# A change to a kernel

A Trainium2 kernel in raw Bass. Each change is traced through the code before it is run; then its result is given, and at the end why.

## The inputs

From the reference program:

~~~python
D_MODEL = 1024
BATCH = 1
SEQ = 512
DEPTH = 2
DEC_BATCH = 8
DEC_SEQ = 4
PAST_LEN = 2048
PAGE_SIZE = 128
F32 = jnp.float32
BRANCH_WIDTH = D_MODEL // 2
N_BRANCH = 4
A_HEAD_DIM = 64
A_HEADS = BRANCH_WIDTH // A_HEAD_DIM
A_KV_HEADS = A_HEADS // 2
IDX_HEADS = 8
IDX_DIM = 64
TOPK_MAX = 256
Q_BLOCK = 128
R_HEADS = 4
R_DK = BRANCH_WIDTH // R_HEADS
R_DV = BRANCH_WIDTH // R_HEADS
R_CHUNK = 128
ROPE_BASE = 10000.0
H_HEADS = 4
H_DK = 128
H_DV = BRANCH_WIDTH // H_HEADS
H_CHUNK = 64
MIN_FORGET = 1e-30
M_HEAD_DIM = 64
M_HEADS = BRANCH_WIDTH // M_HEAD_DIM
M_INNER = M_HEADS * M_HEAD_DIM
M_GROUPS = 2
M_STATE = 128
M_CONV = 4
M_CHUNK = 128
M_CONV_DIM = M_INNER + 2 * M_GROUPS * M_STATE
D_FF = -(-8 * D_MODEL // (3 * 256)) * 256
RMS_EPS = 1e-6
GN_EPS = 1e-6
MASK_VALUE = -1e30
SPLIT_POINTS = tuple(sum(SPLIT_SIZES[:i + 1]) for i in range(len(SPLIT_SIZES) - 1))
D_IN = sum(SPLIT_SIZES)
kernel_name = 'hybrid_dsa_retnet_hgrn2_mamba2_step'
~~~

## The kernel

This version passes the check below. Parts that the changes do not touch are left out, as marked.

~~~python
from contextlib import ExitStack
import numpy as np
import concourse.bass as bass
from concourse import mybir
ALU = mybir.AluOpType
ACT = mybir.ActivationFunctionType
F32 = mybir.dt.float32
I32 = mybir.dt.int32
AX = mybir.AxisListType.X
P = 128
DM = 1024
SEQ = 512
# ... lines 13 to 42 left out
AN = 17840
# ... lines 44 to 61 left out
    sums, masks = [], [np.eye(P)]
    for lv in range(7):
        w = 1 << lv
        block = i // (2 * w)
        right = (i // w) % 2 == 1
        ref = block * 2 * w + w - 1
        s = np.where(right[None, :], (k > ref[None, :]) & (k <= n), (k > n) & (k <= ref[None, :]))
        sums.append(s)
        masks.append((block[:, None] == block[None, :]) & ~right[:, None] & right[None, :])
    put("lv_sum", np.stack(sums, 1))
    put("lv_mask", np.stack([sum(m[:, j * 32:j * 32 + 32] for j in range(4)) for m in masks[:6]], 1))
    put("lns", np.full((P, 1), np.log(P ** -0.5)))
    lg = np.log1p(-np.exp2(-5.0 - np.arange(4)))
    sc = 128 ** -0.5
    put("rdec", np.stack([np.where(k <= n, np.exp(-g * (k + 1.0)) * sc, 0.0) for g in lg], 1))
    put("rq", np.exp(lg[None] * (i[:, None] + 1.0)))
    put("rk", np.exp(lg[None] * (127.0 - i[:, None])) * sc)
    ts = t % TS
    put("rdec_s", np.stack([np.where((t[:, None] <= t[None, :]) & same, np.exp(-g * (ts[:, None] + 1.0)) * sc, 0.0)
                            for g in lg], 1))
    put("rq_s", np.exp(lg[None] * (ts[:, None] + 1.0)))
    put("rk_s", np.exp(lg[None] * (TS - 1.0 - ts[:, None])) * sc)
    freq = (np.float32(10000.0) ** (-np.arange(64, dtype=np.float32) / np.float32(64))).astype(np.float32)
    pos = np.zeros((P, 5), np.float32)
    for tt in range(4):
        pos[:, tt] = tt * P + i
    pos[:NS, 4] = PAST + ts
    ang = (pos[:, :, None] * freq[None, None]).astype(np.float32).astype(np.float64)
    put("cos", np.cos(ang))
    put("sin", np.sin(ang))
    put("neg", np.where(n <= k, 0.0, NEG))
    put("neg_s", np.where((t[None, :] <= t[:, None]) & same, 0.0, NEG))
    put("eps", np.full((P, 1), EPS))
    rep = np.zeros((NS, 2, 4, 8, TS))
    for b in range(NB):
        for tq in range(TS):
            rep[b * TS + tq, b // 4, b % 4, :, tq] = 1
    put("rep", rep)
    r = np.arange(P)
    wsel = np.zeros((P, 2, NB, TS))
    for g in range(2):
        wsel[r, g, 4 * g + r // 32, r % TS] = 1
    put("wsel", wsel)
    put("sum4", r[:, None] % NS == t[None])
    put("block", r[:, None] % 32)
    put("rk_ht", np.stack([np.exp(g * (TS - 1.0 - ts)) * sc for g in lg]).reshape(P, 1))
    put("hsel", (r[:, None] // TS) % 8 == np.arange(8)[None])
    return c.astype(np.float32)
HALF = T // 2
LN_EXP = "natural_log_exp_and_others"
LAYER_SEMS = ("proj_ready", "taken_act", "taken_dve", "weights_in0", "weights_in1", "dve_step", "act_step",
              "merged", "spilled0", "spilled1", "spilled2", "spilled3", "h_ready", "next_tile_in", "ret_stored", "hgrn_stored", "ssm_stored", "x_saved", "x_back", "x_left_back", "q_in",
              "pe_left", "act_left", "dve_left", "pool_left", "sp_left")
ENGINES = ("pe", "act", "dve", "pool", "sp")
def trunk(nc, inp, out):
    es = ExitStack()
    with es:
        sems, stage_sems, stage_stack, group = {}, {}, [None], [None]
        group_sems = {}
        def S(name):
            if name in LAYER_SEMS:
                if name not in sems:
                    sems[name] = es.enter_context(nc.semaphore(name))
                return sems[name]
            if group[0] is not None:
                own, lent = group_sems[group[0]], group_sems.get({"d": "a", "f": "b"}.get(group[0]), {})
                if name not in own:
                    own[name] = list(lent.values())[len(own)] if len(own) < len(lent) else es.enter_context(nc.semaphore(name))
                return own[name]
            if name not in stage_sems:
                stage_sems[name] = stage_stack[0].enter_context(nc.semaphore(name))
            return stage_sems[name]
        def part(run, *args):
            with ExitStack() as stack:
                stage_stack[0] = stack
                run(*args)
                with nc.Block() as block:
                    @block.sync
                    def _(sp):
                        for sem in stage_sems.values():
# ... lines 142 to 149 stand in the diff
            def scalar(self, program):
                self.run["act"] = program
            def vector(self, program):
                self.run["dve"] = program
            def gpsimd(self, program):
                self.run["pool"] = program
            def sync(self, program):
                self.run["sp"] = program
            def __enter__(self):
                parts.append(self)
# ... lines 160 to 175 stand in the diff
                group[0] = None
        parts = []
        def sb(name, n):
            return es.enter_context(nc.sbuf_tensor(name, [P, n], F32))
        def bc(ap, axis, n):
            u = ap.unsqueeze(axis)
            shape = list(u.shape)
            shape[axis] = n
            return u.broadcast_to(shape)
        xT_ = sb("xT", KC * T)
        hT_ = sb("hT", KC * T)
        brT_ = sb("branchT", 16 * T)
        ring_ = sb("ring", 2 * KC * 512)
        cst = sb("cst", NCONST)
        lbt = sb("lb_both", 2 * 512)
        par = sb("layer_params", 2112)
        rows_at = es.enter_context(nc.sbuf_tensor("rows_at", [P, NB * 4], I32))
        stage = sb("stage", 4 * 512)
        dt = sb("dt", 5 * 8)[:, :].rearrange("p (t h) -> p t h", t=5)
        arena = sb("arena", AN)
        spill = nc.dram_tensor("spill", [9, T, 512], F32).ap()
        spill_x = nc.dram_tensor("spill_x", [DM, T], F32).ap()
        spill_q = nc.dram_tensor("spill_q", [512, T], F32).ap()
        saved_x = nc.dram_tensor("saved_x", [DM, T], F32).ap().rearrange("(c p) t -> p c t", p=P)
        ps = [es.enter_context(nc.psum_tensor(f"ps{i}", [P, 512], F32)) for i in range(8)]
        xT = xT_[:, :].rearrange("p (c t) -> p c t", c=KC)
        hT = hT_[:, :].rearrange("p (c t) -> p c t", c=KC)
        brT = brT_[:, :].rearrange("p (c t) -> p c t", c=16)
        slot = [ring_[:, i * 4096:(i + 1) * 4096] for i in range(2)]
        def K(name):
            return cst[:, C[name][0]:C[name][0] + C[name][1]]
        ident, ones, tri, after = K("ident"), K("ones"), K("tri"), K("after")
        eps = K("eps")
        sg = arena[:, AN - 4 * T:AN].rearrange("p (c t) -> p c t", c=4)
        gates = (sg, xT[:, 4:8, :])
        merge_tmp = arena[:, AN - 5 * T:AN - 4 * T].rearrange("p (i t) -> p i t", i=2)
        mg = arena[:, AN - 13 * T:AN - 5 * T].rearrange("p (c t) -> p c t", c=8)
        ANB = AN - 13 * T
        class Arena:
            def __init__(self, t, at=0, end=None):
                self.t, self.at, self.end = t, at, end
            def take(self, *dims):
                n = int(np.prod(dims))
                a = self.t[:, self.at:self.at + n]
                self.at += n
                assert self.end is None or self.at <= self.end, self.at
                if len(dims) == 1:
                    return a
                names = "abcd"[:len(dims)]
                return a.rearrange(f"p ({' '.join(names)}) -> p {' '.join(names)}",
                                   **{x: d for x, d in zip(names, dims)})
        pa = Arena(par, 0, 2112)
        g1, g2 = pa.take(KC), pa.take(KC)
        gq, gk = pa.take(64), pa.take(64)
        ghg, dtb, alog, dskip = pa.take(128), pa.take(8), pa.take(8), pa.take(8)
        gssm = pa.take(512)
        cw, cb = pa.take(4, 8), pa.take(8)
        lb, oml = pa.take(512), pa.take(512)
        class Chain:
            def __init__(self, name):
                self.sem, self.n = S(name), 0
            def link(self, eng, ins):
                ins.then_inc(self.sem, 1)
                self.n += 1
                eng.wait_ge(self.sem, self.n)
        vch, ach = Chain("dve_step"), Chain("act_step")
        jobs = [("aq", A_Q, 512), ("akv", A_K, 512), ("iq", A_IQ, 512), ("ikiw", A_IK, 80)]
        jobs += [(f"r{i}", R_Q + 512 * i, 512) for i in range(3)] + [("c2", C_Q + 1024, 512), ("r3", R_Q + 1536, 512)]
        jobs += [("c0", C_Q, 512), ("c3", C_Q + 1536, 512), ("z", M_Z, 512), ("c1", C_Q + 512, 512)]
        jobs += [("xbc0", M_X, 512), ("xbc1", M_X + 512, 512)]
        for n in range(4):
            for db in range(2):
                if n == 0 and db == 0:
                    jobs += [("gate00", GATES, 512)]
                n2, d2 = n + db, 1 - db
                if n2 < 4:
                    jobs += [(f"gate{n2}{d2}", GATES + n2 * DM + d2 * 512, 512)]
                jobs += [(f"wb{n}{db}", (n, db), 512)]
        jobs += [(f"wo{db}", db, 512) for db in range(2)]
        jobs += [(f"gu{i}", i, 512) for i in range(11)]
# ... lines 256 to 469 left out
        def fill_to(who, eng, upto):
            if who == "pe":
                for x in range(done["pe"], upto):
                    k = max(i for i in range(len(table)) if starts[i] <= x)
                    product(eng, k, x - starts[k])
# ... lines 475 to 477 left out
            take_to(who, eng, k - 1)
        def take_to(who, eng, upto):
            for k in range(done[who], upto):
                if who == "act" and table[k][0][:4] == "gate" and table[k][5] == "act":
                    last = [i for i in range(k) if table[i][5] == "dve" and
                            table[i][0][3:] == table[k][0][5:]]
                    if last:
                        eng.wait_ge(S("taken_dve"), taken_by(last[-1])[1])
                (take_act if who == "act" else take_dve)(eng, k)
            done[who] = max(done[who], upto)
        def finish_to(who, eng, name):
            if who == "pe":
                fill_to("pe", eng, starts[END[name]])
            else:
                take_to(who, eng, END[name])
        class Share:
            def __init__(self, last, weights):
                self.a = {w: starts_at[0] for w in ("pe", "act", "dve")}
                self.a0, self.b = starts_at[0], starts[END[last]]
                self.cum = np.cumsum(weights) / np.sum(weights)
                self.p = {"pe": 0, "act": 0, "dve": 0}
                self.last = last
                starts_at[0] = self.b
            def point(self, who, eng):
                x = self.a0 + int(round((self.b - self.a0) * self.cum[self.p[who]]))
                self.p[who] += 1
                fill_to(who, eng, x)
            def end(self, who, eng):
                assert self.p[who] in (0, len(self.cum)) or who == "dve", (who, self.p[who], len(self.cum))
                finish_to(who, eng, self.last)
        starts_at = [0]
        def prologue():
            ar = Arena(arena, 0, AN)
# ... lines 511 to 584 left out
        def rms_act(act, nth):
            act.preload_act_table_set("natural_log")
            act.wait_ge(S(f"sq_summed{nth}"), 1)
            act.activation(rstd[:, 0:HALF], ps[0][:, 0:HALF], ACT.Ln, bias=eps, scale=1.0 / DM)
            ach.link(act, act.activation(rstd[:, HALF:T], ps[1][:, 0:HALF], ACT.Ln, bias=eps, scale=1.0 / DM))
            act.activation(rstd, rstd, ACT.Exp, scale=-0.5).then_inc(S(f"rstd_ready{nth}"), 1)
# ... lines 591 to 606 left out
        def stage_a(l):
            lay = bass.ds(l, 1)
            ar = Arena(arena, 0, AN)
# ... lines 610 to 621 left out
            tmp = Arena(brT_, 4 * T, 16 * T).take(5, 512)
            kdup = ar.take(5, 4, 2, 64)
            ssq, ssk = ar.take(5 * 8), ar.take(5 * 4)
            with Part("a_norm", "a", 0) as a_norm:
# ... lines 626 to 654 left out
            with Part("a_turn", "a", 1) as a_turn:
# ... lines 656 to 688 left out
                def _(pe):
                    share_t.point("pe", pe)
                    a_turn.enter("pe", pe)
# ... lines 692 to 728 left out
            ar = Arena(arena, keep + 4 * T, AN)
# ... lines 730 to 739 left out
            with Part("a_attend", "a", 2) as a_attend:
# ... lines 741 to 744 left out
                def _(pe):
                    share.point("pe", pe)
                    a_attend.enter("pe", pe)
# ... lines 748 to 803 left out
                            act.wait_ge(S("idx_logits"), n + 1)
                            if n >= 2:
                                act.wait_ge(S("idx_summed"), n - 1)
                            act.activation(R[:, n % 2, 0:L], ps[h % 4][:, 0:L], ACT.Relu, scale=0.125).then_inc(S("idx_relu"), 1)
                            if h % 2:
                                share.point("act", act)
                        share.point("act", act)
                        def probs(h):
                            n = i * 8 + h
                            act.wait_ge(S("att_max"), n + 1)
                            if n >= 2:
                                act.wait_ge(S("probT_ready"), n - 1)
                            act.activation(Pr[:, n % 2, 0:L], St[:, n % 2, 0:L], ACT.Exp, bias=mx[:, n % 2, 0:1],
                                           accum_out=sm[:, n % 2, 0:1]).then_inc(S("att_probs"), 1)
                        def take_turned(h):
                            n = i * 8 + h
                            act.wait_ge(S("probT_ready"), n + 1)
                            if n >= 2:
                                act.wait_ge(S("att_values"), n // 2)
                            act.activation(PT[:, n % 2, 0:L], ps[2 + n % 2][:, 0:L], ACT.Copy).then_inc(S("probT_taken"), 1)
                        probs(0)
                        for hp in range(4):
                            probs(2 * hp + 1)
                            share.point("act", act)
                            take_turned(2 * hp)
                            share.point("act", act)
                            if hp < 3:
                                probs(2 * hp + 2)
                            take_turned(2 * hp + 1)
                            share.point("act", act)
                        act.wait_ge(S("att_values"), 4 * i + 4)
                        act.activation(brT[:, 0:4, i * P:i * P + P], ps[4 + i % 2][:, :].rearrange("p (c t) -> p c t", c=4), ACT.Copy).then_inc(S("att_out_taken"), 1)
                    share.end("act", act)
                @a_attend.vector
                def _(dve):
                    for i in range(NT):
                        L = (i + 1) * P
                        dve.wait_ge(S("idx_relu"), i * 8 + 1)
                        vch.link(dve, dve.memset(score[:, 0:L], 0.0))
                        for h in range(8):
                            n = i * 8 + h
                            dve.wait_ge(S("idx_relu"), n + 1)
                            ins = dve.scalar_tensor_tensor(score[:, 0:L], R[:, n % 2, 0:L], iwn[:, i, h:h + 1],
                                                           score[:, 0:L], ALU.mult, ALU.add)
                            ins.then_inc(S("idx_summed"), 1)
                            dve.wait_ge(S("idx_summed"), n + 1)
                        vch.link(dve, dve.tensor_tensor(score[:, L - P:L], score[:, L - P:L], K("neg"), ALU.add))
                        topk(dve, score[:, 0:L], work[:, 0:L], bias[:, 0:L], m8, TOPK_P if L > TOPK_P else L)
                        vch.link(dve, dve.tensor_tensor(bias[:, L - P:L], bias[:, L - P:L], K("neg"), ALU.add))
                        for h in range(9):
                            n = i * 8 + h
                            if h < 8:
                                dve.wait_ge(S("att_scores"), n + 1)
                                if n >= 2:
                                    dve.wait_ge(S("att_probs"), n - 1)
                                dve.scalar_tensor_tensor(St[:, n % 2, 0:L], ps[n % 2][:, 0:L], 0.125, bias[:, 0:L],
                                                         ALU.mult, ALU.add).then_inc(S("att_biased"), 1)
                                dve.wait_ge(S("att_biased"), n + 1)
                                dve.tensor_reduce(mx[:, n % 2, 0:1], St[:, n % 2, 0:L], AX, ALU.max, negate=True).then_inc(S("att_max"), 1)
                            if h >= 1:
                                dve.wait_ge(S("att_probs"), n)
                                vch.link(dve, dve.reciprocal(sm[:, (n - 1) % 2, 1:2], sm[:, (n - 1) % 2, 0:1]))
                                pr = Pr[:, (n - 1) % 2, 0:L]
                                dve.tensor_scalar(pr, pr, sm[:, (n - 1) % 2, 1:2], None, ALU.mult).then_inc(S("att_normed"), 1)
            stage_a_sample(l, idx_at, keep, vn, kTs, iwn, qT, ikT, iqT)
        def topk(dve, score, work, bias, m8, k):
            if k >= score.shape[1]:
                vch.link(dve, dve.memset(bias, 0.0))
                return
            for r in range(k // 8):
                src = score if r == 0 else work
                m = m8[0:score.shape[0], r % 2, :]
                vch.link(dve, dve.max(m, src))
                vch.link(dve, dve.match_replace(work, m, src, TAKEN))
            vch.link(dve, dve.tensor_scalar(bias, work, TAKEN, NEG, ALU.not_equal, ALU.mult))
        def stage_a_sample(l, idx_at, keep, vn, kTs, iwn, qT, ikT, iqT):
            ar = Arena(arena, keep, AN)
            score = ar.take(LK)
            St = ar.take(2, LK)
            keep2 = ar.at
            ba = Arena(brT_, 4 * T, 16 * T)
            qz = ba.take(2, 8, 8, 4)
            iqz = ba.take(2, 8, 8, 4)
            kx = ar.take(4, 2, 4, 64)
            ikc = ar.take(2, 2, 512)
            R = ar.take(2, 512)
            WS = ar.take(2, NS)
            w8, wcol = ar.take(2, 8), ar.take(2)
            m8 = ba.take(2, 8)
            KT = ba.take(4, 2, 512)
            ba2 = Arena(brT_, 4 * T + 1040, 16 * T)
            Os = ba2.take(NB, 256)
            mx, sm = ba.take(2), ba.take(4)
            pages = [ba.take(4, 256)]
            ia = Arena(arena, idx_at, keep)
            pages += [ia.take(4, 256) for _ in range(2)]
            ar = Arena(arena, keep2, AN)
            pages += [ar.take(4, 256) for _ in range(3)]
            PT = ar.take(17, P)
            n_rows = DEPTH * inp["cache_k"].shape[1] * 32
            def gather(pool, dst, name, b, c, sem):
                src = inp[name].rearrange("l n (k x) g d -> (l n k) (x g d)" if name != "cache_kidx" else "l n (k x) d -> (l n k) (x d)", x=4)
                at = bass.IndirectOffsetOnAxis(ap=rows_at[:, b * 4 + c:b * 4 + c + 1], axis=0)
                pool.indirect_dma_start(dst, None, src, at, bounds_check=n_rows - 1).then_inc(S(sem), 16)
            steps = [(c, g, pr) for c in range(4) for g in range(2) for pr in range(2)]
            def k_at(q):
                return 4 * (q // 16) + q % 4, q % 16 // 4
# ... lines 911 to 917 stand in the diff
                @a_sample.gpsimd
                def _(pool):
                    def load_kidx(s):
                        c, g, pr = steps[s]
                        for x in range(2):
                            gather(pool, kx[:, s % 4, x].rearrange("p x d -> p (x d)"), "cache_kidx", 4 * g + 2 * pr + x, c, f"kidx_in{s % 4}{x}")
# ... lines 924 to 934 stand in the diff
                    for q in range(1, 64):
                        if 6 <= q < 38:
                            pool.wait_ge(S("k_turned"), 2 * (q - 6) + 2)
                        elif q >= 38:
                            pool.wait_ge(S("v_used"), q - 37)
                        load_page(q)
                    for x in range(8):
                        pool.wait_ge(S(f"kidx_in{x // 2}{x % 2}"), 16 * 4)
                    for x in range(6):
                        pool.wait_ge(S(f"page_in{x}"), 16 * len(range(x, 64, 6)))
                    pool.dma_reset()
                @a_sample.tensor
                def _(pe):
                    share.point("pe", pe)
                    a_sample.enter("pe", pe)
                    for g in range(2):
                        mm = pe.matmul(ps[4][:, g * 8:g * 8 + 8], K("rep")[0:NS, g * P:g * P + P], iwn[0:NS, 4, :])
                    mm.then_inc(S("w_spread"), 1)
                    def turn_kidx(s):
                        for x in range(2):
                            pe.wait_ge(S(f"kidx_in{s % 4}{x}"), 16 * (s // 4 + 1))
                        if s >= 2:
                            pe.wait_ge(S("ikc_ready"), s - 1)
                        for x in range(2):
                            for y in range(2):
                                src = kx[:, s % 4, x, 2 * y:2 * y + 2].rearrange("p z d -> p (z d)")
                                mm = pe.transpose(ps[s % 2][:, x * 256 + y * P:x * 256 + y * P + P], src, ident)
                        mm.then_inc(S("kidx_turned"), 1)
                    def weigh(u, w):
                        c, g = u // 2, u % 2
                        pe.wait_ge(S("sidx_relu"), u + 1)
                        if g == 0 and c >= 2:
                            pe.wait_ge(S("sidx_taken"), c - 1)
                        pe.matmul(ps[4 + c % 2][0:NS, 0:w], WS[:, g, :], R[:, u % 2, 0:w], start=(g == 0), stop=(g == 1)).then_inc(S("sidx_weighed"), 1)
                    turn_kidx(0)
                    for u in range(10):
                        c, g = u // 2, u % 2
                        w = 512 if c < 4 else NS
                        if c < 4:
                            for pr in range(2):
                                s = 2 * u + pr
                                if s + 1 < len(steps):
                                    turn_kidx(s + 1)
                                share.point("pe", pe)
                            pe.wait_ge(S("ikc_ready"), 2 * u + 2)
                        if u == 0:
                            pe.wait_ge(S("iq_padded"), 1)
                            pe.wait_ge(S("wsel_ready"), 1)
                        if u >= 2:
                            pe.wait_ge(S("sidx_relu"), u - 1)
                        for z in range(2 if c < 4 else 1):
                            for bb in range(4):
                                keys = ikc[:, u % 2, bb // 2, bb % 2 * 256:bb % 2 * 256 + 256] if c < 4 else ikT[:, SEQ:T]
                                mm = pe.matmul(ps[2 + u % 2][bb * 32:bb * 32 + 32, z * 256:z * 256 + min(w, 256)],
                                               iqz[:, z, 4 * g + bb].rearrange("p h t -> p (h t)"), keys)
                        mm.then_inc(S("sidx_logits"), 1)
                        if u >= 1:
                            weigh(u - 1, 512 if u < 9 else NS)
                    weigh(9, NS)
                    def turn_keys(q):
                        pe.wait_ge(S(f"page_in{q % 6}"), 16 * (q // 6 + 1))
                        for j in range(2):
                            if q:
                                pe.wait_ge(S("kt_ready"), 2 * q + j - 1)
                            for x in range(4):
                                mm = pe.transpose(ps[j][:, x * P:x * P + P], pages[q % 6][:, x, j * P:j * P + P], ident)
                            mm.then_inc(S("k_turned"), 1)
                    pe.wait_ge(S("ikc_ready"), 16)
                    pe.wait_ge(S("q_padded"), 1)
                    pe.wait_ge(S("sidx_taken"), 5)
                    for u in range(10):
                        g, c = u // 5, u % 5
                        w = 512 if c < 4 else NS
                        if c < 4:
                            for bb in range(4):
                                turn_keys(g * 16 + c * 4 + bb)
                                share.point("pe", pe)
                            pe.wait_ge(S("kt_ready"), 2 * (g * 16 + c * 4 + 4))
                        if u >= 2:
                            pe.wait_ge(S("sa_taken"), u - 1)
# ... lines 1015 to 1065 left out
                @a_sample.scalar
                def _(act):
                    share.point("act", act)
                    for u in range(10):
                        c = u // 2
                        w = 512 if c < 4 else NS
                        if c < 4:
                            for pr in range(2):
                                s = 2 * u + pr
                                act.wait_ge(S("kidx_turned"), s + 1)
# ... lines 1076 to 1121 left out
                @a_sample.vector
# ... lines 1123 to 1175 left out
        def stage_retention(l):
            lay = bass.ds(l, 1)
            ar = Arena(arena, 0, ANB)
# ... lines 1179 to 1185 left out
            sc = Arena(brT_, 8 * T, 16 * T)
# ... lines 1187 to 1195 left out
            with Part("retention", "b", 4) as retention:
                @retention.tensor
                def _(pe):
# ... lines 1199 to 1206 left out
                    retention.enter("pe", pe)
# ... lines 1208 to 1395 left out
        def stage_hgrn(l):
            lay = bass.ds(l, 1)
            ar = Arena(arena, 0, ANB)
# ... lines 1399 to 1408 left out
            st = Arena(stage, 0, 4 * 512)
# ... lines 1410 to 1412 left out
            E = (Arena(brT_, 0, 4 * T).take(2, 8, P), Arena(brT_, 12 * T, 16 * T).take(2, 8, P))
# ... lines 1414 to 1416 left out
            Es = Arena(brT_, 0, 4 * T).take(416)
            Ez = Es[:, 0:384].rearrange("p (h s t) -> p h s t", h=4, s=3)
            dec = Es[:, 384:416].rearrange("p (h b) -> p b h", h=4)
            sa = Arena(brT_, 12 * T, 16 * T)
# ... lines 1421 to 1431 left out
            with Part("hgrn", "c", 5) as hgrn:
# ... lines 1433 to 1450 left out
                def _(pe):
# ... lines 1452 to 1520 left out
                    hgrn.enter("pe", pe)
# ... lines 1522 to 1827 left out
        def stage_ssm(l):
            lay = bass.ds(l, 1)
            ar = Arena(arena, 0, ANB)
# ... lines 1831 to 1833 left out
            raw = Arena(brT_, 0, 8 * T).take(8, SEQ + 3)
            ar = Arena(arena, 2 * 4 * 512 + NB * 4 * P + 4 * P, ANB)
            raws = ar.take(8, NB, 7)
            xs_in = ar.take(8, NS)
            cv = Arena(brT_, 12 * T, 16 * T)
# ... lines 1839 to 1845 left out
            with Part("conv", "d", 6) as conv:
# ... lines 1847 to 1903 left out
                def _(pe):
                    share_c.point("pe", pe)
                    conv.enter("pe", pe)
# ... lines 1907 to 1928 left out
                def _(sp):
# ... lines 1930 to 1938 left out
                    S0 = arena[:, 2 * 4 * 512:2 * 4 * 512 + NB * 4 * P].rearrange("p (b h e) -> p (b h) e", b=NB, h=4)
# ... lines 1940 to 1944 left out
            ar = Arena(arena, keep, ANB)
            z = ar.take(2, 512)
            h0 = Arena(brT_, 0, 8 * T).take(NB, 4, P)
# ... lines 1948 to 1968 left out
            with Part("scan", "d", 7) as scan:
# ... lines 1970 to 1999 left out
                def _(pe):
# ... lines 2001 to 2010 left out
                    scan.enter("pe", pe)
# ... lines 2012 to 2219 left out
        def stage_ff(l):
            ff = Arena(arena, 0, AN - 4 * T).take(FC, T)
            ff_end = FC * T
            rest = Arena(arena, ff_end, AN - 4 * T)
            br = Arena(brT_, T, 16 * T)
            t_gu = br.take(3, 4, HALF)
            s_wo = Arena(brT_, T, 16 * T).take(2, 3, 4, P)
            t_wo = Arena(brT_, 7 * T, 16 * T).take(3, 4, HALF)
            t_dn = [br.take(3, 6, HALF), Arena(hT_, 0, KC * T).take(3, 5, HALF)]
            s_gu = [Arena(arena, ff_end, AN - 4 * T).take(3, 4, P), Arena(stage, 0, 4 * 512).take(3, 4, P)]
            s_dn = [rest.take(3, 6, P), Arena(brT_, T, 16 * T).take(3, 6, P)]
# ... lines 2231 to 2276 left out
            with Part("ff", "f", 8) as ff_part:
# ... lines 2278 to 2281 left out
                def _(pe):
                    ff_part.enter("pe", pe)
# ... lines 2284 to 2448 left out
        with nc.Fori(0, DEPTH) as l:
# ... lines 2450 to 2455 left out
            with nc.Block() as block:
# ... lines 2457 to 2501 left out
                def _(sp):
                    def clear(name, behind):
                        behind.enter("sp", sp)
# ... lines 2505 to 2526 left out
        def epilogue():
            ar = Arena(arena, 0, AN)
# ... lines 2529 to 2574 left out
~~~

## The check

Each version is built for the chip and then run in the instruction-level simulator with its race detector on. The run must end, and the outputs must be finite and agree with the reference within bounds. A version can fail by a data race, a semaphore race, a deadlock, NaN or inf, wrong values, a read of memory that it has not written, or a refusal by the build. The simulator fills memory that was never written with NaN and refuses most reads of bytes that still belong to an earlier tile.

## Change 1, to the kernel above

~~~diff
--- before.py
+++ after.py
@@ -142,8 +142,8 @@
                             sp.sem_clear(sem)
                 stage_sems.clear()
         class Part:
-            def __init__(self, name, group, nth):
-                self.name, self.group, self.nth = name, group, nth
+            def __init__(self, name, group, nth, enters=("pe",)):
+                self.name, self.group, self.nth, self.enters = name, group, nth, enters
                 self.run = {}
             def tensor(self, program):
                 self.run["pe"] = program
@@ -160,16 +160,17 @@
                 return self
             def __exit__(self, *_):
                 return False
-            def enter(self, who, eng):
-                if self.nth:
+            def enter(self, who, eng, nth=None):
+                nth = self.nth if nth is None else nth
+                if nth:
                     for other in ENGINES:
                         if other != who:
-                            eng.wait_ge(S(f"{other}_left"), self.nth)
+                            eng.wait_ge(S(f"{other}_left"), nth)
             def all_of(self, who, eng):
                 group[0] = self.group
                 group_sems.setdefault(self.group, {})
                 if who in self.run:
-                    if who != "pe":
+                    if who not in self.enters:
                         self.enter(who, eng)
                     self.run[who](eng)
                 eng.drain().then_inc(S(f"{who}_left"), 1)
@@ -911,7 +912,7 @@
             def v_at(q):
                 return (q - 32) // 4, q % 4
             share = Share("xbc1", [8] + [1.2] * 16 + [2.6] * 32 + [6, 8] + [4] + [1] * 16 + [3] + [1] * 16)
-            with Part("a_sample", "a", 3) as a_sample:
+            with Part("a_sample", "a", 3, ("pe", "pool")) as a_sample:
                 @a_sample.sync
                 def _(sp):
                     stream(sp, J["xbc1"] + 3, l)
@@ -924,11 +925,14 @@
                     def load_page(q):
                         (b, c), name = (k_at(q), "cache_k") if q < 32 else (v_at(q), "cache_v")
                         gather(pool, pages[q % 6].rearrange("p x n -> p (x n)"), name, b, c, f"page_in{q % 6}")
+                    a_sample.enter("pool", pool, 2)
                     pool.memset(iqz, 0.0).then_inc(S("iqz_zero"), 1)
                     pool.memset(qz, 0.0).then_inc(S("qz_zero"), 1)
-                    for s in range(len(steps)):
-                        if s >= 4:
-                            pool.wait_ge(S("kidx_turned"), s - 3)
+                    for s in range(4):
+                        load_kidx(s)
+                    a_sample.enter("pool", pool)
+                    for s in range(4, len(steps)):
+                        pool.wait_ge(S("kidx_turned"), s - 3)
                         load_kidx(s)
                     load_page(0)
                     pool.wait_ge(S("sidx_weighed"), 10)
~~~

### Trace

**Step 1. The hunks.**
- Hunk 1: `Part.__init__` gains `enters=("pe",)`, the engines whose programs place their own entry waits.
- Hunk 2: `enter` gains `nth`, a threshold for the `*_left` waits. `all_of` skips the automatic `enter` for every engine in `self.enters`.
- Hunk 3: `a_sample` (group "a", nth 3) gets `("pe", "pool")`.
- Hunk 4: the Pool program enters at 2, memsets `iqz` and `qz` in `brT_`, issues `load_kidx(0..3)` into all four slots of `kx` in `arena`, enters at 3, then runs s = 4 to 15. Semaphores touched: `*_left`, `iqz_zero`, `qz_zero`, `kidx_in{s}{x}`, `kidx_turned`. No shape or PSUM bank changes.

**Step 2. Do other Parts keep their entry?** With the default `("pe",)`, `who not in self.enters` equals the old `who != "pe"`. With `nth=None`, `nth = self.nth if nth is None else nth` gives the old number, and nth 0 still skips the waits. Parts other than `a_sample` are unchanged. In `a_sample` only Pool loses the automatic wait, and it has two explicit ones.

**Step 3. What does threshold 2 mean?** Each engine ends each Part with `eng.drain().then_inc(S(f"{who}_left"), 1)`. The Parts in order are `a_norm` (0), `a_turn` (1), `a_attend` (2), `a_sample` (3). A value of 2 on `act_left` means that ACT has left `a_norm` and `a_turn`. It says nothing about `a_attend`. After `a_sample.enter("pool", pool, 2)`, PE, ACT, DVE and SP may all still be inside `a_attend`. The old wait for 3 covered that Part. So two memsets and eight gathers (four s, two x) now run beside `a_attend`.

**Step 4. Could this deadlock?** The two waits ask for 2 and then 3 of the other four engines. Those engines reach 3 by finishing `a_attend`, and nothing printed there waits on `a_sample`'s Pool semaphores. Pool's own `pool_left` reaches 3 before its `a_sample` program begins, so PE's entry into `a_sample` is not held by it. For s = 4 the wait is `kidx_turned >= 1`, for s = 15 it is 12, as before. No cycle appears.

**Step 5. Are the semaphore counts right?** Each `kidx_in{s % 4}{x}` is incremented by s, s+4, s+8 and s+12, so by 64. PE waits for `16 * (s // 4 + 1)`, and the tail waits for `16 * 4`. Slot s is reissued only after `kidx_turned >= s - 3`, and PE has by then waited for that slot's earlier full 16. Only one DMA per semaphore is in flight. The counts close.

**Step 6. The memsets in `brT_`.** `ba = Arena(brT_, 4 * T, 16 * T)`, with `qz` and `iqz` 2*8*8*4 = 512 words each, so `brT_` columns 4T to 4T+1024. The earlier `tmp` at 4T is declared for the first Parts, and the threshold of 2 puts `a_norm` and `a_turn` behind it. In `a_attend` the printed `brT` write is `brT[:, 0:4, i * P:i * P + P]`, which stays under 4T. On the printed lines nothing overlaps; the unseen lines 748 to 803 could, and are not guessed at.

**Step 7. Where does `kx` lie?** In `stage_a_sample`, `ar = Arena(arena, keep, AN)`. `score = ar.take(LK)` and `St = ar.take(2, LK)` come first, then `kx = ar.take(4, 2, 4, 64)`. LK is not printed, but the loop over c has four chunks of 512 and one of NS, that is 2048 + 32 = 2080, which fits `PT = ar.take(17, P)` of 2176. NS is NB*TS = 8*4 = 32, and T = 512 + 32 = 544. So `kx` starts at keep + 3*2080 = keep + 6240. Its slots are 512 words each:
- s = 0: keep + 6240 to 6752
- s = 1: 6752 to 7264
- s = 2: 7264 to 7776
- s = 3: 7776 to 8288

**Step 8. What does `a_attend` hold there?** Its arena is `Arena(arena, keep + 4 * T, AN)`, starting at keep + 2176. The takes (730 to 739) are left out, but the uses show the widths. The last trip i = 3 has L = 512:
- `score[:, 0:L]`, `work[:, 0:L]`, `bias[:, 0:L]`: 3*512 = 1536
- `R`, `St`, `Pr`, `PT`, each `[:, n % 2, 0:L]`: 4*1024 = 4096
- `m8`, `mx`, `sm`: a few tens

With separate takes from that arena the total is at least 5632, ending near keep + 7808 plus the small ones. This covers `kx` slots 0 to 2 entirely and the start of slot 3. Could aliasing save it? `R` (index phase) might share with `Pr`; then 1536 + 3072 = 4608 still ends at keep + 6784, above 6240. The exact take order is unseen, but the buffers would need more sharing than that, or another home, to stay below `kx`.

**Step 9. Does anything else order the gathers behind those accesses?** ACT writes `act.activation(Pr[:, n % 2, 0:L], ...)` and `act.activation(PT[:, n % 2, 0:L], ...)` in every trip from i = 0 to 3. DVE reads and rescales `pr`. The gather is `pool.indirect_dma_start(dst, None, src, at, ...).then_inc(S(sem), 16)`, preceded only by the threshold-2 waits and two Pool memsets. First trip, s = 0: no `kidx_turned` wait, and `a_sample.enter("pool", pool)` comes after all four loads. Nothing printed joins ACT or DVE in `a_attend` with the Pool queue. The Trainium skill's architecture page says that engines run in parallel and meet only through semaphores, and that unsynchronised access to the same memory is a hazard. Its DMA page likewise leaves ordering to semaphores. So a gather's write to `kx` and an `a_attend` write or read of the same columns are unordered.

**Step 10. Remaining places.** `rows_at` is read earlier than before by at most one Part; its writer is not among the printed lines. Gather destinations, dtypes and bounds checks are unchanged, so the build has nothing new to refuse.

**Step 11. Weighing.** The first fault expected is the gather for s = 0 to 3 landing in `arena` columns that `a_attend` still uses, since the only preceding wait is for 2. Corrupted probabilities or keys would follow as wrong values, but the race detector should report the unordered pair first. The remaining doubt is the left-out takes, which could place those buffers elsewhere. The forecast is a data race.

Verdict before the run: it fails with a data race (chance of passing: 21 in 100).

### Result

The version failed with a data race.

~~~text
RaceCondition: Single-core race (core 0)
WRITE(arena) without proper synchronization with prior op WRITE(arena) that updates kidx_in30 to 16, but this WRITE only waited on kidx_in30 >= 0. The prior op is SDMA packets on SWDGE queue 0 (qPoolDynamic) engines 0,1,2,3,4,5,6,7,8,9,10,11,12,13,14,15 (#6 on engine 0).
Prior Instruction I-11319 :  PL DMACopy out=[dt.float32@arena_set+14056:[[17840, 128], [1, 256]]] in=[dt.float32@in_cache_kidx_set:[[256, 10240], [1, 256]], dt.int32@rows_at_set+24:[[32, 128], [1, 1]], R[Pool_val_10239_11317]] queue=qPoolDynamic mode=Copy oob_is_err=True cce_op=AluOpType.bypass single_packet=False ant_dge_precooked=False  update:S[kidx_in30]+=16
Current Instruction I-8117 : DVE TensorReduce wait:S[att_biased]>=1 out=[dt.float32@arena_set+14104:[[17840, 128], [1, 1]]] in=[dt.float32@arena_set+11032:[[17840, 128], [1, 128]]] op=AluOpType.max axis=AxisListType.X negate=True  update:S[att_max]++1
~~~

## Trying a fix

Step 9 found it. `kidx_in30` names slot 3, x=0, at arena 14056 to 14312; the `a_attend` TensorReduce writes `mx` at 14104. Thus `kx` starts at 12520, and `Pr` and `PT` likely overlap too. Taking `ikc` first moves `kx` to 14568, likely beyond those buffers.

~~~diff
--- before.py
+++ after.py
@@ -886,6 +886,6 @@
             qz = ba.take(2, 8, 8, 4)
             iqz = ba.take(2, 8, 8, 4)
+            ikc = ar.take(2, 2, 512)
             kx = ar.take(4, 2, 4, 64)
-            ikc = ar.take(2, 2, 512)
             R = ar.take(2, 512)
             WS = ar.take(2, NS)
~~~

Both tiles hold 2048 words, so the total is unchanged and the early gathers write 14568 to 16616. `ikc` takes 12520 to 14568 but is written only inside `a_sample`, after the full entry. Later pages still wait for `sidx_weighed` 10, by which PE has finished with both tiles. The main risk is a left-out `a_attend` buffer above 14568, or one in `brT_` under the early memsets. A pass is likely. Chance of passing: 82 in 100.

The patched version passed the check.

The pass confirms that the two 2048-word tiles can trade places, with `kx` clear of what `a_attend` uses; it was not run on a chip. This cures the fault: the overlap in `arena` is gone, no wait is added, and both the entry at 2 and all eight early gathers stay. Nothing of the change is given up. That the attend buffers end below 14568 was inferred partly from left-out takes. No other printed place needs mending.

## Why change 1 failed

Two accesses to the same columns, at least one of them a write, need either an order between them or separate places. The rule is in the code and the Trainium skill's architecture page: engines run in parallel and meet only through semaphores. Before the change, `all_of` made Pool wait for 3, so every other engine had left `a_attend` before any gather. A chip would be harmed too: a late gather could replace a row maximum, or `a_attend` could spoil loaded keys (not run).

The trace in hindsight. The forecast was right, by the real cause. Step 8 decided it, with step 9 closing off any ordering; both hold.

The message settles step 8's doubt about the unseen takes. With LK at 2080, as step 7 inferred, keep is 6280, so the attend arena starts at 8456. Step 8's 5632 words plus 16 for `m8` end at 14104, just where `mx` begins. The sharing that step 8 allowed for did not occur.

Steps 7 and 8 rested on left-out lines for LK and the takes. Step 6's question about the memsets rests on unseen lines; the patched version keeps those memsets early and passes.

To carry over. When an engine's entry wait is lowered so that its loads or memsets start during an earlier part, lay the columns they write over every buffer that part still uses in the same tensor, down to small ones such as `mx`. Where they meet, move one of them or keep a wait that orders the two.
